# A change to a kernel

A Trainium2 kernel in raw Bass for eight cores. Each change is traced through the code before it is run; then its result is given, and at the end why.

## The inputs

From the reference program:

~~~python
D_MODEL = 1024
BATCH = 8
SEQ = 4096
DEPTH = 1
CHUNK = 64
Q_BLOCK = 128
N_MEM = 256
HEAD_DIM = 64
A_HEADS = 4
A_QK_DIM = HEAD_DIM
A_V_DIM = 2 * HEAD_DIM
B_HEADS = 8
B_DIM = HEAD_DIM
B_LEFT_CHUNKS = 8
B_BAND = B_LEFT_CHUNKS + 1
REL_CLIP = 128
C_HEADS = 4
C_DIM = 128
D_FF = 2816
ROPE_THETA = 10000.0
EPS = 1e-6
NEG = -1e30
N_BRANCH = 3
A_Q = A_HEADS * 2 * A_QK_DIM
A_V = A_HEADS * A_V_DIM
B_W = B_HEADS * B_DIM
C_W = C_HEADS * C_DIM
BRANCH_W = 512
IN_COLS = 2 * A_Q + A_V + 3 * B_W + C_W
def setup_inputs(seed: int = 0) -> dict:
    key = jax.random.key(seed)
    ks = iter(jax.random.split(key, 40))
    L, D, F = DEPTH, D_MODEL, D_FF
    def w(shape, fan_in):
        return jax.random.normal(next(ks), shape, jnp.float32) * (fan_in ** -0.5)
    def gain(shape):
        return 1.0 + 0.01 * jax.random.normal(next(ks), shape, jnp.float32)
    def small(shape, s):
        return s * jax.random.normal(next(ks), shape, jnp.float32)
    return {
        "x": jax.random.normal(next(ks), (BATCH, SEQ, D), jnp.float32),
        "mem": jax.random.normal(next(ks), (BATCH, N_MEM, D), jnp.float32),
        "ffn1_norm": gain((L, D)),
        "ffn1_wg": w((L, D, F), D),
        "ffn1_wu": w((L, D, F), D),
        "ffn1_wd": w((L, F, D), F),
        "mix_norm": gain((L, D)),
        "w_in": w((L, D, IN_COLS), D),
        "a_q_norm": gain((L, A_QK_DIM)),
        "a_k_norm": gain((L, A_QK_DIM)),
        "a_lambda": small((L, 4, A_QK_DIM), 0.1),
        "a_sub_norm": gain((L, A_V_DIM)),
        "b_q_norm": gain((L, B_DIM)),
        "b_k_norm": gain((L, B_DIM)),
        "b_rel_bias": small((L, B_HEADS, 2 * REL_CLIP + 1), 0.1),
        "mem_norm": gain((L, D)),
        "w_mem_kv": w((L, D, 2 * C_W), D),
        "c_q_norm": gain((L, C_DIM)),
        "c_k_norm": gain((L, C_DIM)),
        "w_gate": w((L, D, N_BRANCH * D), D),
        "b_gate": small((L, N_BRANCH * D), 0.01),
        "w_branch": w((L, N_BRANCH, BRANCH_W, D), BRANCH_W),
        "w_out": w((L, D, D), D),
        "ffn2_norm": gain((L, D)),
        "ffn2_wg": w((L, D, F), D),
        "ffn2_wu": w((L, D, F), D),
        "ffn2_wd": w((L, F, D), F),
        "final_norm": gain((L, D)),
    }
~~~

## The kernel

This version passes the check below. Parts that the changes do not touch are left out, as marked.

~~~python
import math
from contextlib import ExitStack
import numpy as np
import concourse.bass as bass
import concourse.mybir as mybir
from concourse.bass_utils import run_bass_kernel_spmd
F32 = mybir.dt.float32
BF16 = mybir.dt.bfloat16
AF = mybir.ActivationFunctionType
ALU = mybir.AluOpType
AX = mybir.AxisListType.X
D = 1024
SEQ = 4096
NMEM = 256
DFF = 2816
NFC = DFF // 128
T = 512
EPS = 1e-6
NSLOT = 4
SLOTW = 4096
LA = 6
LAMBDA_INIT = 0.8 - 0.6 * math.exp(-0.3 * 0)
PV_FFN1, PV_MIX, PV_FFN2, PV_FIN, PV_MEMN = 0, 8, 16, 24, 32
PV_BG = 40
PV_AQ, PV_AK, PV_ASUB, PV_BQ, PV_BK, PV_CQ, PV_CK = 64, 65, 66, 67, 68, 69, 70
PV_SUBROW = 72
PV_LAM = 200
AVW = 130
BVW = 66
NPV = PV_LAM + 256
CM_INV1024, CM_BD64, CM_C128, CM_ONES, CM_IDENT, CM_ROT, CM_MASKA, CM_ONESL, CM_ONESR, CM_SEL0, CM_SEL1 = range(11)
NCM = 11
NEG = -30000.0
SM_NEGLAM, SM_GSUB, SM_EPS, SM_ONE = 0, 1, 2, 8
CSCALE = 128.0 ** -0.5
# ... lines 36 to 64 left out
UNITS, UOFF, WALLW = build_units()
# ... lines 66 to 105 left out
    def colmajor(v):
        return v.reshape(8, 128).T
# ... lines 108 to 162 left out
    def then_inc(self, sem, value=1):
        return self
    def wait_ge(self, sem, value):
        return self
    def matmul(self, *a, **k):
        return self
    def activation(self, *a, **k):
        return self
    def copy(self, *a, **k):
        return self
    def mul(self, *a, **k):
        return self
    def tensor_tensor(self, *a, **k):
        return self
    def scalar_tensor_tensor(self, *a, **k):
        return self
    def tensor_scalar(self, *a, **k):
        return self
    def tensor_copy(self, *a, **k):
        return self
    def reciprocal(self, *a, **k):
        return self
    def reduce_sum(self, *a, **k):
        return self
    def memset(self, *a, **k):
        return self
    def dma_start(self, *a, **k):
        return self
class Waits:
    def __init__(self, e):
        self.e = e
        self.seen = {}
    def wait_ge(self, name, sem, value):
        if value > self.seen.get(name, 0):
            self.seen[name] = value
            self.e.wait_ge(sem, value)
# ... lines 199 to 214 left out
    def sig(self, name, *key):
        n = self.count[name] = self.count.get(name, 0) + 1
        assert self.dry or self.value[(name, *key)] == n
        self.value[(name, *key)] = n
        return self._sem(name), 1
# ... lines 220 to 224 left out
    def at(self, name, *key):
        return name, self._sem(name), (self.value.get((name, *key), 1) if self.dry else self.value[(name, *key)])
    def vacant(self, key, bank):
        b, n = self.need[bank]
        self.bank[key] = (bank, self.tenants[bank])
        self.tenants[bank] += 1
        self.need[bank] = (bank, self.tenants[bank])
        return f"free{b}", self._sem(f"free{b}"), n
# ... lines 233 to 237 left out
    def filled(self, key):
        return self.sig(f"full{self.bank[key][0]}", key)
    def full(self, key):
        return self.at(f"full{self.bank[key][0]}", key)
    def release(self, key):
        return self._sem(f"free{self.bank[key][0]}"), 1
    def released(self, key):
        b, n = self.bank.get(key, (0, 0))
        return f"free{b}", self._sem(f"free{b}"), n + 1
class Rotation:
    def __init__(self, banks):
        self.n = 0
        self.over(banks)
    def over(self, banks):
        self.banks = list(banks)
        return self
    def take(self):
        b = self.banks[self.n % len(self.banks)]
        self.n += 1
        return b
JOBS = [(nm, 2 * g + i) for g in range(2) for nm in ("bv", "av") for i in range(2)]
JOBS += [(nm, i) for nm in ("ak", "aq", "bk", "bq", "cq") for i in range(4)]
ROPED = ("ak", "aq")
TOKEN_MAJOR = ("av", "bv")
FM = [i for i, (nm, _) in enumerate(JOBS) if nm not in TOKEN_MAJOR]
RP = [i for i, (nm, _) in enumerate(JOBS) if nm in ROPED]
JOB = {j: i for i, j in enumerate(JOBS)}
JOB_CM = {"ak": CM_BD64, "aq": CM_BD64, "bk": CM_BD64, "bq": CM_BD64, "cq": CM_C128}
JOB_PV = {"ak": PV_AK, "aq": PV_AQ, "bk": PV_BK, "bq": PV_BQ, "cq": PV_CQ}
def build_program(S=SEQ, debug=False):
    NT = S // T
    NKB = S // 128
    nc = bass.Bass("TRN2", target_bir_lowering=False)
    xT = nc.dram_tensor("xT", [D, S], F32, kind="ExternalInput").ap()
    memT = nc.dram_tensor("memT", [D, NMEM], F32, kind="ExternalInput").ap()
    wall = nc.dram_tensor("wall", [128, WALLW], F32, kind="ExternalInput").ap()
    pvec_d = nc.dram_tensor("pvec", [128, NPV], F32, kind="ExternalInput").ap()
    cmat_d = nc.dram_tensor("cmat", [128, NCM * 128], F32, kind="ExternalInput").ap()
    cos_d = nc.dram_tensor("cosT", [128, S], F32, kind="ExternalInput").ap()
    sin_d = nc.dram_tensor("sinT", [128, S], F32, kind="ExternalInput").ap()
    btab_d = nc.dram_tensor("btab", [128, 8, 640], F32, kind="ExternalInput").ap()
    outT = nc.dram_tensor("outT", [D, S], F32, kind="ExternalOutput").ap()
    scr = nc.dram_tensor("scr", [128, WALLW], BF16, kind="Internal").ap()
    es = ExitStack()
    def sb(name, shape, dt):
        return es.enter_context(nc.sbuf_tensor(name, shape, dt))
    akT = sb("akT", [128, 4, S], BF16)
    avc = sb("avc", [128, NKB, 4, AVW], BF16)
    bkT = sb("bkT", [128, 4, 1024], BF16)
    bvc = sb("bvc", [128, 8, 8, BVW], BF16)
    x_sb = sb("x_sb", [128, 8, T], F32)
    hT = sb("hT", [128, 8, T], BF16)
    U = sb("U", [128, 24, T], BF16)
    wring = sb("wring", [128, NSLOT, SLOTW], BF16)
    cos_sb = sb("cos_sb", [128, T], F32)
    sin_sb = sb("sin_sb", [128, T], F32)
    BT = sb("BT", [128, 8, 640], BF16)
    mkT = sb("mkT", [128, 4, NMEM], BF16)
    mvc = sb("mvc", [128, 2, 4, AVW], BF16)
    cm = sb("cm", [128, NCM, 128], BF16)
    pv = sb("pv", [128, PV_LAM], F32)
    sm = sb("sm", [128, 16], F32)
    smb = sb("smb", [128, 24], F32)
    asm = sb("asm", [128, 48], F32)
    sqh = sb("sqh", [128, 2, T], BF16)
    ftmp = sb("ftmp", [128, 6, T], F32)
    etmp = sb("etmp", [128, 6, T], BF16)
    qn = sb("qn", [128, 2, T], BF16)
    psall = es.enter_context(nc.psum_tensor("psall", [128, 8, 512], F32))
    ps = [psall[:, i, :] for i in range(8)]
    def hid(fc):
        return U[:, fc, :]
    def C(i, m=128):
        return cm[:, i, 0:m]
    def aqT(h):
        return U[:, h, :]
    def bqT(c):
        return U[:, 4 + c, :]
    def cqT(h):
        return U[:, 8 + h, :]
    def oT(n, k):
        return U[:, 12 + 4 * n + k, :]
    def yT(k):
        return U[:, k, :]
    lamv = ftmp[:, 1, 0:256]
    ERING, BLAG = 7, 3
    def a_exp(n, comp):
        k = 2 * (n % ERING) + comp
        return etmp[:, k, :] if k < 6 else U[:, 10 + k, :]
    def b_exp(n):
        k = n % ERING
        return etmp[:, 2 * k:2 * k + 2, :] if k < 3 else U[:, 2 * k - 6:2 * k - 4, :] if k < 5 else U[:, 2 * k + 10:2 * k + 12, :]
    def a_weighted(t):
        nkb = 4 * t + 4
        plan, done = [], 0
        for n in range(4 * nkb):
            now = []
            if done % nkb == 0 and done > 0 and n - done < 4:
                plan.append(now)
                continue
            if n - done >= 2:
                now.append(done)
                done += 1
                if n - done >= 2 and done % nkb and n % 2 == 0:
                    now.append(done)
                    done += 1
            plan.append(now)
        plan[-1] += range(done, 4 * nkb)
        return plan
    Uf = U[:, 8:24, :].bitcast(F32).rearrange("p (k a) c -> p k (a c)", a=2)
    xflat = x_sb[:, :, :].rearrange("p a b -> p (a b)")
    rn = ftmp[:, 5, :]
    eps_ap = sm[:, SM_EPS:SM_EPS + 1]
    oraw = ftmp[:, 0:3, :].rearrange("p a b -> p (a b)")[:, 0:1032].rearrange("p (a c) -> p a c", c=129)
    odiff = ftmp[:, 5, :].rearrange("p (a c) -> p a c", c=128)
    osqr = oraw[:, 0:4, 0:128]
    onorm = sqh[:, 0, :].rearrange("p (a c) -> p a c", c=128)
    brec = [asm[:, 16 + 8 * k:24 + 8 * k].rearrange("p (a b) -> p a b", a=2) for k in range(2)]
    crec = [asm[:, 32 + 4 * k:36 + 4 * k].rearrange("p (a b) -> p a b", a=2) for k in range(2)]
    gsub_row = pv[:, PV_SUBROW:PV_SUBROW + 128]
    etf = etmp[:, :, :].rearrange("p (a b) c -> p a (b c)", b=2).bitcast(F32)
    one_ap = sm[:, SM_ONE:SM_ONE + 1]
    def gain(col):
        return pv[:, col:col + 1]
    def xnext(kc):
        return ftmp[:, 3 + kc, :] if kc < 2 else etf[:, kc - 2, :] if kc < 5 else ftmp[:, kc - 5, :]
    def xnext_sq(kc):
        return (qn, sqh)[kc % 4 // 2][:, kc % 2, :]
    def job_dst(t, nm, i):
        if nm == "ak":
            return akT[:, i, t * T:(t + 1) * T]
        if nm == "aq":
            return aqT(i)
        if nm == "bk":
            return bkT[:, i, (t % 2) * T:(t % 2) * T + T]
        if nm == "bq":
            return bqT(i)
        if nm == "cq":
            return cqT(i)
        if nm == "av":
            return avc[:, t * 4 + i, :, 0:128]
        return bvc[:, (t * 4 + i) % 8, :, 0:64]
    per_tile = [f"ffn1_up{i}" for i in range(11)] + [f"ffn1_dn{dc}" for dc in range(8)]
    per_tile += ["in_bv", "in_av", "in_ak", "in_aq", "in_bk", "in_bq", "in_cq"]
    for dc in range(8):
        per_tile.append(f"gate{dc}")
        if dc % 2 == 0:
            per_tile.append(f"br{dc // 2}")
    per_tile += ["wo0", "wo1"]
    per_tile += [f"ffn2_up{i}" for i in range(11)] + [f"ffn2_dn{dc}" for dc in range(8)]
    UIDX = {nm: k for k, (nm, w) in enumerate(UNITS)}
    UOFF["mem"] = (0, 2 * 8 * NMEM)
    stream = []
    for t in range(NT):
        for nm in per_tile:
            if t == 0 and nm == "ffn1_dn3":
                stream.append((t, "mem"))
            if t == 0 and nm == "in_bv":
                stream += [(t, "mk"), (t, "mv")]
            stream.append((t, nm))
    place = {u: i for i, u in enumerate(stream)}
    unit_end = {}
    def home(nm):
        return UIDX[nm] % 5
    def is_cast(i):
        t, nm = stream[i]
        return nm != "mem" and (nm in ("mk", "mv") or t <= home(nm))
    def is_kept(i):
        t, nm = stream[i]
        return nm not in ("mem", "mk", "mv") and t == home(nm) and t + 1 < NT
    i_mem = place[0, "mem"]
    memx = wring[:, i_mem % NSLOT, :].bitcast(F32).rearrange("p (k s) -> p k s", k=8)
    memh = etmp[:, 0:4, :].rearrange("p a (b s) -> p (a b) s", b=2)
    memsq = [w[:, :, :].rearrange("p a (b s) -> p (a b) s", b=2) for w in (qn, sqh)]
    V = Values()
    sig, dsig, at = V.sig, V.dsig, V.at
    vacant, beside, filled, full, release, released = V.vacant, V.beside, V.filled, V.full, V.release, V.released
    NORM_GAIN = (PV_FFN1, PV_MIX, PV_FFN2, PV_FIN)
    def b_blocks(t):
        return list(range(max(0, 4 * t - 4), 4 * t + 4))
# ... lines 418 to 420 left out
    def b_order(t):
        return [(cc, j) for cc in range(4) for j in b_blocks(t)]
    def half(hf):
        return slice(256 * hf, 256 * hf + 256)
# ... lines 425 to 428 left out
    WO_GROUPS = [(dc, hf) for hf in range(2) for dc in range(8)]
    def bank_of(key):
        return ps[V.bank[key][0]]
    def tick(tails):
        for g in list(tails):
            if next(g, "end") == "end":
                tails.remove(g)
    def landed(i):
        return at(("cast" if is_cast(i) else "w") + str(i % NSLOT), i)
# ... lines 438 to 443 left out
    def pe_program(e):
# ... lines 445 to 452 left out
        def Wv(i, off, n):
            return wring[:, i % NSLOT, off:off + n]
# ... lines 455 to 488 left out
        def memory():
            nb = Rotation(range(6))
            i, iv = unit("mk"), unit("mv")
            for step in range(6):
                if step < 4:
                    key = ("mk", step)
                    q.wait_ge(*vacant(key, b := nb.take()))
                    for kc in range(8):
                        q.wait_ge(*at("mh", kc))
                        mm = e.matmul(ps[b][:, 0:NMEM], Wv(i, (step * 8 + kc) * 128, 128), memh[:, kc, :],
                                      start=(kc == 0), stop=(kc == 7))
                    mm.then_inc(*filled(key))
                else:
                    key = ("mv", step - 4)
                    q.wait_ge(*vacant(key, b := nb.take()))
                    for kc in range(8):
                        mm = e.matmul(ps[b][:, :], memh[:, kc, (step - 4) * 128:(step - 3) * 128], Wv(iv, kc * 512, 512),
                                      start=(kc == 0), stop=(kc == 7))
                    mm.then_inc(*filled(key))
                if step >= 2:
                    h = step - 2
                    key = ("mkst", h)
                    q.wait_ge(*vacant(key, b := nb.take()))
                    q.wait_ge(*at("mksq", h))
                    e.matmul(ps[b][:, 0:NMEM], C(CM_C128), sqh[:, h % 2, 0:NMEM], start=True, stop=True).then_inc(*filled(key))
            unit_end[i] = ("mk", 3)
            unit_end[iv] = ("mv", 1)
        def ffn(t, f):
            nb = Rotation(range(7))
            first = 0
            if f == 2:
                slots = [unit("ffn2_up0"), unit("ffn2_up1")]
                banks = [nb.take() for _ in range(6)]
                for hf in range(2):
                    for fc in range(3):
# ... lines 524 to 539 left out
            for fc in range(first, NFC):
                if fc % 2 == 0:
                    i = unit(f"ffn{f}_up{fc // 2}")
                for part in range(2):
                    key = ("gu"[part], t, f, fc)
                    q.wait_ge(*vacant(key, b := nb.take()))
                    for kc in range(8):
                        if f == 1:
# ... lines 548 to 552 left out
                if f == 1 and fc == 0 and t > 0:
                    q.wait_ge(*at("xsq", t - 1, 3, 7))
                    stat_mm(t - 1, 3, 7, U[:, 23, :])
            nb.over(range(5 if t == 0 and f == 1 else 6))
            slots, before = {}, None
            for dc, hf in down_groups(f):
# ... lines 559 to 564 left out
                cols = slice(0, T) if hf is None else half(hf)
                q.wait_ge(*vacant(key, b := nb.take()))
                for fc in range(NFC):
                    q.wait_ge(*released(("u", t, f, fc)))
# ... lines 569 to 589 left out
        def projections(t):
            nb = Rotation(range(8))
            slot = {}
            for step in range(len(JOBS) + 2):
                if step < len(JOBS):
                    nm, ci = JOBS[step]
                    if ci == 0:
                        slot[nm] = unit(f"in_{nm}")
                    i = slot[nm]
                    key = ("pj", t, step)
                    q.wait_ge(*vacant(key, b := nb.take()))
                    for kc in range(8):
                        q.wait_ge(*at("h", t, 1, kc, int(nm not in TOKEN_MAJOR or ci >= 2)))
                        if nm in TOKEN_MAJOR:
                            mm = e.matmul(ps[b][:, :], hT[:, kc, ci * 128:(ci + 1) * 128], Wv(i, kc * 512, 512),
                                          start=(kc == 0), stop=(kc == 7))
                        else:
                            mm = e.matmul(ps[b][:, :], Wv(i, (ci * 8 + kc) * 128, 128), hT[:, kc, :],
                                          start=(kc == 0), stop=(kc == 7))
                    mm.then_inc(*filled(key))
                    unit_end[i] = key
                if step == 0 and t > 0:
                    stat_group(t, 1, 7, 1)
                if step - 1 in FM:
                    key = ("hs", t, step - 1)
                    q.wait_ge(*vacant(key, b := nb.take()))
                    q.wait_ge(*at("hsq", t, step - 1))
                    e.matmul(ps[b][:, :], C(JOB_CM[JOBS[step - 1][0]]), sqh[:, FM.index(step - 1) % 2, :],
                             start=True, stop=True).then_inc(*filled(key))
                if step - 2 in RP:
                    key = ("rt", t, step - 2)
                    q.wait_ge(*vacant(key, b := nb.take()))
                    q.wait_ge(*released(("pj", t, step - 2)))
                    e.matmul(ps[b][:, :], C(CM_ROT), qn[:, RP.index(step - 2) % 2, :],
                             start=True, stop=True).then_inc(*filled(key))
        def a_tail(t, h, nb):
            for _ in range(11 if h < 3 else 13):
                yield
            key = ("otr", t, h)
            q.wait_ge(*vacant(key, b := nb.take()))
            q.wait_ge(*at("onorm", t, h))
            for qb in range(4):
                mm = e.matmul(ps[b][:, qb * 128:qb * 128 + 128], onorm[:, qb, :], C(CM_IDENT), start=(qb == 0),
                              stop=(qb == 3), skip_group_check=True)
            mm.then_inc(*filled(key))
            yield
        def attention_a(t, tails, nb):
            nkb = 4 * t + 4
            order = [(h, j) for h in range(4) for j in range(nkb)]
            q.wait_ge(*at("vones"))
            def weighted(n):
                h, j = order[n]
                qb0 = max(j - 4 * t, 0)
                if j == 0:
                    q.wait_ge(*vacant(("ao", t, h, 0), 0))
                    q.wait_ge(*beside(("ao", t, h, 0), 1))
                    q.wait_ge(*vacant(("ao", t, h, 1), 2))
                if j >= 4 * t:
                    q.wait_ge(*released(("pj", t, JOB["av", j - 4 * t])))
                for comp in range(2):
                    E = a_exp(n, comp)
                    q.wait_ge(*released(("aS", t, h, j, comp)))
                    for qb in range(qb0, 4):
                        g = 4 * comp + qb
                        mm = e.matmul(ps[g // 3][:, (g % 3) * 129:(g % 3) * 129 + 129], E[:, qb * 128:qb * 128 + 128],
                                      avc[:, j, h, 0:129], start=(j == 0 and g % 3 == 0), stop=(j == nkb - 1),
                                      skip_group_check=True)
                mm.then_inc(*sig("apv", t, h, j))
            plan = a_weighted(t)
            for n, (h, j) in enumerate(order):
                q.wait_ge(*at("rope", t, JOB["aq", h]))
                q.wait_ge(*at("rope", t, JOB["ak", h]))
                c0 = max(j - 4 * t, 0) * 128
                diag = j >= 4 * t
                bs = []
                for comp in range(2):
                    q.wait_ge(*vacant(("aS", t, h, j, comp), b := nb.take()))
                    bs.append(b)
                for comp in range(2):
                    rows = slice(comp * 64, comp * 64 + 64)
                    mm = e.matmul(ps[bs[comp]][:, c0:T], akT[rows, h, j * 128:(j + 1) * 128], aqT(h)[rows, c0:T],
                                  start=True, stop=not diag, skip_group_check=True)
                    if diag:
                        mm = e.matmul(ps[bs[comp]][:, c0:c0 + 128], C(CM_IDENT), C(CM_MASKA), start=False,
                                      stop=True, skip_group_check=True)
                    mm.then_inc(*filled(("aS", t, h, j, comp)))
                for w in plan[n]:
                    weighted(w)
                tick(tails)
                if j == nkb - 1:
                    while tails:
                        tick(tails)
                    g = a_tail(t, h, nb if h < 3 else Rotation((3,)))
                    next(g)
                    tails.append(g)
        def turn(key, bank, src, ready):
            q.wait_ge(*ready)
            q.wait_ge(*vacant(key, bank))
            for qb in range(4):
                mm = e.matmul(ps[bank][:, qb * 128:qb * 128 + 128], src[:, qb * 128:qb * 128 + 128], C(CM_IDENT),
                              start=(qb == 0), stop=(qb == 3), skip_group_check=True)
            mm.then_inc(*filled(key))
        def b_tail(t, cc):
            for _ in range(10):
                yield
            turn(("btr", t, cc), (cc % 2) * 2, qn[:, cc % 2, :], released(("bO", t, cc)))
            yield
        def attention_b(t, tails):
            nb = Rotation((4, 6))
            order = b_order(t)
            q.wait_ge(*at("bones"))
            def weighted(n):
                cc, j = order[n]
                qlo, qhi, _, _ = b_cols(t, j)
                bo = (cc % 2) * 2
                if j == order[0][1]:
                    q.wait_ge(*vacant(("bO", t, cc), bo))
                    q.wait_ge(*beside(("bO", t, cc), bo + 1))
                q.wait_ge(*released(("pj", t, JOB["bv", 3])))
                q.wait_ge(*at("bE", t, cc, j))
                for half in range(2):
                    for qb in range(qlo, qhi + 1):
                        o = (qb - 4 * t) * 65
                        mm = e.matmul(ps[bo + half][:, o:o + 65], b_exp(n)[:, half, (qb - qlo) * 128:(qb - qlo) * 128 + 128],
                                      bvc[:, j % 8, 2 * cc + half, 0:65], start=(j == order[0][1] and qb == qlo),
                                      stop=(j == order[-1][1]), skip_group_check=True)
                mm.then_inc(*sig("bpv", t, cc, j))
            for n, (cc, j) in enumerate(order):
                _, _, c0, c1 = b_cols(t, j)
                key = ("bS", t, cc, j)
                q.wait_ge(*released(("pj", t, JOB["bq", cc])))
                q.wait_ge(*released(("pj", t, JOB["bk", cc])))
                q.wait_ge(*vacant(key, b := nb.take()))
                q.wait_ge(*beside(key, b + 1))
                for half in range(2):
                    rows = slice(half * 64, half * 64 + 64)
                    mm = e.matmul(ps[b + half][:, 0:c1 - c0], bkT[rows, cc, (j % 8) * 128:(j % 8 + 1) * 128],
                                  bqT(cc)[rows, c0:c1], start=True, stop=True)
                mm.then_inc(*filled(key))
                tick(tails)
                tick(tails)
                if cc == 0 and j == order[-1][1]:
                    while tails:
                        tick(tails)
                if n >= BLAG:
                    weighted(n - BLAG)
                if j == order[-1][1]:
                    g = b_tail(t, cc)
                    next(g)
                    tails.append(g)
            for n in range(len(order) - BLAG, len(order)):
                weighted(n)
        def attention_c(t, tails):
            nb = Rotation((4, 5, 6, 7))
            q.wait_ge(*at("mones"))
            q.wait_ge(*released(("mv", 1)))
            for step in range(6):
                if step < 4:
                    h = step
                    q.wait_ge(*released(("pj", t, JOB["cq", h])))
                    q.wait_ge(*released(("mk", h)))
                    for mb in range(2):
                        key = ("cS", t, h, mb)
                        q.wait_ge(*vacant(key, b := nb.take()))
                        e.matmul(ps[b][:, :], mkT[:, h, mb * 128:(mb + 1) * 128], cqT(h),
                                 start=True, stop=True).then_inc(*filled(key))
                if step == 0:
                    while tails:
                        tick(tails)
                if 1 <= step < 5:
                    h = step - 1
                    bo = (h % 2) * 2
                    q.wait_ge(*vacant(("cO", t, h), bo))
                    q.wait_ge(*beside(("cO", t, h), bo + 1))
                    for mb in range(2):
                        q.wait_ge(*released(("cS", t, h, mb)))
                        for qb in range(4):
                            mm = e.matmul(ps[bo + qb // 2][:, (qb % 2) * 129:(qb % 2) * 129 + 129],
                                          etmp[:, (2 * h + mb) % 6, qb * 128:qb * 128 + 128], mvc[:, mb, h, 0:129],
                                          start=(mb == 0 and qb % 2 == 0), stop=(mb == 1), skip_group_check=True)
                        mm.then_inc(*sig("cpv", t, h, mb))
                if step >= 2:
                    h = step - 2
                    turn(("ctr", t, h), (h % 2) * 2, qn[:, h % 2, :], released(("cO", t, h)))
        def gates(t):
            nb = Rotation(range(7))
            for dc in range(8):
                i = unit(f"gate{dc}")
                if dc % 2 == 0:
                    ib = unit(f"br{dc // 2}")
                for n in range(3):
                    key = ("pg", t, dc, n)
                    q.wait_ge(*vacant(key, b := nb.take()))
                    for kc in range(8):
                        mm = e.matmul(ps[b][:, :], Wv(i, (n * 8 + kc) * 128, 128), hT[:, kc, :],
                                      start=(kc == 0), stop=(kc == 7))
                    mm.then_inc(*filled(key))
                unit_end[i] = key
                for n in range(3):
                    key = ("pb", t, dc, n)
                    q.wait_ge(*vacant(key, b := nb.take()))
                    for kc in range(4):
                        if n == 0:
                            q.wait_ge(*released(("otr", t, kc)))
                        else:
                            q.wait_ge(*released((("btr", "ctr")[n - 1], t, kc)))
                        mm = e.matmul(ps[b][:, :], Wv(ib, (((dc % 2) * 3 + n) * 4 + kc) * 128, 128), oT(n, kc),
                                      start=(kc == 0), stop=(kc == 3))
                    mm.then_inc(*filled(key))
                unit_end[ib] = key
            nb.over(range(6))
            slots, before = [unit("wo0"), unit("wo1")], None
            for dc, hf in WO_GROUPS:
                key = ("po", t, dc, hf)
                q.wait_ge(*vacant(key, b := nb.take()))
                for kc in range(8):
                    q.wait_ge(*at("y", t, kc))
                    mm = e.matmul(ps[b][:, half(hf)], Wv(slots[dc // 4], ((dc % 4) * 8 + kc) * 128, 128),
                                  yT(kc)[:, half(hf)], start=(kc == 0), stop=(kc == 7))
                mm.then_inc(*filled(key))
                unit_end[slots[dc // 4]] = key
                if before is not None:
                    stat_group(t, 2, *before)
                before = (dc, hf)
        q.wait_ge(*at("cm"))
        for t in range(NT):
            if t == 0:
                for kc in range(8):
                    q.wait_ge(*at("x0sq" + "ad"[kc % 2], t, kc))
                    stat_mm(t, 0, kc, U[:, kc, :])
            ffn(t, 1)
            if t == 0:
                memory()
            projections(t)
            tails, nb = [], Rotation((3, 4, 5, 6, 7))
            attention_a(t, tails, nb)
            attention_b(t, tails)
            attention_c(t, tails)
            gates(t)
            ffn(t, 2)
    def act_program(e):
        q = Waits(e)
        def setup():
            q.wait_ge(*at("lamsum", 1))
            e.activation(out=sm[:, 6:8], in_=sm[:, 4:6], func=AF.Exp).then_inc(*sig("lamexp"))
        def rstd(out, p, key, name, *event):
            e.activation(out=out, in_=p, func=AF.Ln, bias=eps_ap, scale=1.0).then_inc(*release(key))
            q.wait_ge(*released(key))
            e.activation(out=out, in_=out, func=AF.Exp, scale=-0.5).then_inc(*sig(name, *event))
        def memory_norm():
            q.wait_ge(*full(("ms",)))
            rstd(rn[:, 0:NMEM], bank_of(("ms",))[:, 0:NMEM], ("ms",), "mr")
        def memory_square():
            q.wait_ge(*landed(i_mem))
            for g in range(2):
                e.activation(out=memsq[g], in_=memx[:, 4 * g:4 * g + 4, :],
                             func=AF.Square, scale=1.0).then_inc(*sig("msq", g))
        def memory():
            for step in range(5):
                if step < 4:
                    h = step
                    q.wait_ge(*full(("mk", h)))
                    if h >= 2:
                        q.wait_ge(*full(("mkst", h - 2)))
                    e.activation(out=sqh[:, h % 2, 0:NMEM], in_=bank_of(("mk", h))[:, 0:NMEM], func=AF.Square,
                                 scale=1.0).then_inc(*sig("mksq", h))
                if step >= 1:
                    h = step - 1
                    q.wait_ge(*full(("mkst", h)))
                    if h >= 2:
                        q.wait_ge(*released(("mk", h - 2)))
                    rstd(ftmp[:, h % 2, 0:NMEM], bank_of(("mkst", h))[:, 0:NMEM], ("mkst", h), "mkr", h)
            for mb in range(2):
                q.wait_ge(*full(("mv", mb)))
                e.copy(out=mvc[:, mb, :, 0:128],
                       in_=bank_of(("mv", mb))[:, :].rearrange("p (a c) -> p a c", c=128)).then_inc(*release(("mv", mb)))
        def x_square(t, n, dc, key):
            q.wait_ge(*released(key))
            if n == 1 and dc >= 2:
                q.wait_ge(*at("statmm", t, n, dc - 2, 1))
            elif dc >= 2:
                q.wait_ge(*at("statmm", t, n, dc - 2))
            e.activation(out=U[:, 22 + dc % 2, :], in_=x_sb[:, dc, :], func=AF.Square,
                         scale=1.0).then_inc(*sig("xsq", t, n, dc))
        def x_square_half(t, n, dc, hf, key):
            q.wait_ge(*released(key))
            if dc >= 2:
                q.wait_ge(*at("statmm", t, n, dc - 2, hf))
            e.activation(out=U[:, 22 + dc % 2, half(hf)], in_=x_sb[:, dc, half(hf)], func=AF.Square,
                         scale=1.0).then_inc(*sig("xsq", t, n, dc, hf))
        def norm_half(t, n, hf):
            key = ("st", t, n, hf)
            q.wait_ge(*full(key))
            if n == 2:
                q.wait_ge(*at("h", t, 1, 7, 1))
            elif t > 0:
                q.wait_ge(*at("h", t - 1, 3, 7))
            else:
                q.wait_ge(*at("h", t, 0, 7))
            rstd(rn[:, half(hf)], bank_of(key)[:, 0:256], key, "r", t, n, hf)
        def norm(t, n):
            key = ("st", t, n)
            q.wait_ge(*full(key))
# ... lines 893 to 943 left out
        def projections(t):
            for step in range(len(JOBS) + 1):
                if step < len(JOBS):
                    nm, ci = JOBS[step]
                    key = ("pj", t, step)
                    q.wait_ge(*full(key))
                    if nm == "av":
                        e.copy(out=job_dst(t, nm, ci),
                               in_=bank_of(key)[:, :].rearrange("p (a c) -> p a c", c=128)).then_inc(*release(key))
                    elif nm == "bv":
                        e.copy(out=job_dst(t, nm, ci),
                               in_=bank_of(key)[:, :].rearrange("p (a c) -> p a c", c=64)).then_inc(*release(key))
                    else:
                        m = FM.index(step)
                        if m >= 2:
                            q.wait_ge(*full(("hs", t, FM[m - 2])))
                        e.activation(out=sqh[:, m % 2, :], in_=bank_of(key)[:, :], func=AF.Square,
                                     scale=1.0).then_inc(*sig("hsq", t, step))
                if step - 1 in FM:
                    m = FM.index(step - 1)
                    q.wait_ge(*full(("hs", t, step - 1)))
                    if m >= 2:
                        q.wait_ge(*released(("pj", t, FM[m - 2])))
                    rstd(ftmp[:, m % 2, :], bank_of(("hs", t, step - 1))[:, :], ("hs", t, step - 1), "hr", t, step - 1)
        def a_tail(t, h):
            for _ in range(8 if h < 3 else 5):
                yield
            q.wait_ge(*at("oss", t, h))
            e.activation(out=asm[:, 12:16], in_=asm[:, 8:12], func=AF.Ln, bias=eps_ap,
                         scale=1.0 / 128).then_inc(*sig("oln", t, h))
            q.wait_ge(*at("oln", t, h))
            e.activation(out=asm[:, 12:16], in_=asm[:, 12:16], func=AF.Exp, scale=-0.5).then_inc(*sig("or", t, h))
            yield
        def attention_a(t, tails):
            nkb = 4 * t + 4
            for h in range(4):
                for j in range(nkb):
                    c0 = max(j - 4 * t, 0) * 128
                    if h * nkb + j >= ERING:
                        ph, pj = divmod(h * nkb + j - ERING, nkb)
                        q.wait_ge(*at("apv", t, ph, pj))
                    for comp in range(2):
                        key = ("aS", t, h, j, comp)
                        q.wait_ge(*full(key))
                        e.activation(out=a_exp(h * nkb + j, comp)[:, c0:T], in_=bank_of(key)[:, c0:T],
                                     func=AF.Exp, scale=0.125).then_inc(*release(key))
                    tick(tails)
                    if t == 0 and h >= 2:
                        hb = 4 * h - 8 + j
                        q.wait_ge(*at("btmask", 1))
                        bexp = e.activation(out=BT[:, hb, :], in_=BT[:, hb, :], func=AF.Exp, scale=1.0)
                        if hb == 7:
                            bexp.then_inc(*sig("btexp"))
                while tails:
                    tick(tails)
                g = a_tail(t, h)
                next(g)
                tails.append(g)
        def attention_b(t, tails):
            order = b_order(t)
            for n, (cc, j) in enumerate(order):
                _, _, c0, c1 = b_cols(t, j)
                key = ("bS", t, cc, j)
                if n >= ERING:
                    q.wait_ge(*at("bpv", t, *order[n - ERING]))
                q.wait_ge(*full(("bS", t, cc, j)))
                b = V.bank[key][0]
                e.activation(out=b_exp(n)[:, :, 0:c1 - c0], in_=psall[:, b:b + 2, 0:c1 - c0], func=AF.Exp,
                             scale=0.125).then_inc(*release(key))
                tick(tails)
                tick(tails)
                if cc == 0 and j == order[-1][1]:
                    while tails:
                        tick(tails)
        def attention_c(t):
            for h in range(4):
                for mb in range(2):
                    key = ("cS", t, h, mb)
                    if h == 3:
                        q.wait_ge(*at("cpv", t, 0, mb))
                    q.wait_ge(*full(key))
                    e.activation(out=etmp[:, (2 * h + mb) % 6, :], in_=bank_of(key)[:, :], func=AF.Exp,
                                 scale=CSCALE).then_inc(*release(key))
        def gates(t):
            for dc in range(8):
                for n in range(3):
                    key = ("pg", t, dc, n)
                    gf = ftmp[:, n, :]
                    q.wait_ge(*full(key))
                    e.activation(out=gf, in_=bank_of(key)[:, :], func=AF.Exp, bias=smb[:, dc * 3 + n:dc * 3 + n + 1],
                                 scale=-1.0).then_inc(*release(key))
                    q.wait_ge(*released(key))
                    e.activation(out=gf, in_=gf, func=AF.Ln, bias=one_ap, scale=1.0).then_inc(*sig("gate2", t, dc, n))
                    if dc >= 2:
                        q.wait_ge(*at("y", t, dc - 2))
                    q.wait_ge(*at("gate2", t, dc, n))
                    e.activation(out=etmp[:, (dc * 3 + n) % 6, :], in_=gf, func=AF.Exp,
                                 scale=-1.0).then_inc(*sig("gate3", t, dc, n))
            for dc, hf in WO_GROUPS:
                x_square_half(t, 2, dc, hf, ("po", t, dc, hf))
                if dc == 7:
                    norm_half(t, 2, hf)
        setup()
        for t in range(NT):
# ... lines 1048 to 1057 left out
            tails = []
            attention_a(t, tails)
            attention_b(t, tails)
            attention_c(t)
            gates(t)
            ffn(t, 2)
    def dve_program(e):
# ... lines 1065 to 1097 left out
        def memory():
            for h in range(4):
                q.wait_ge(*at("mkr", h))
                e.scalar_tensor_tensor(out=mkT[:, h, :], in0=bank_of(("mk", h))[:, 0:NMEM], scalar=gain(PV_CK),
                                       in1=ftmp[:, h % 2, 0:NMEM], op0=ALU.mult,
                                       op1=ALU.mult).then_inc(*release(("mk", h)))
# ... lines 1104 to 1113 left out
                dst = hT[:, kc, :] if n < 3 else Uf[:, kc, :]
                src = xnext(kc) if n == 0 and t > 0 else x_sb[:, kc, :]
                e.scalar_tensor_tensor(out=dst, in0=src, scalar=gain(NORM_GAIN[n] + kc), in1=rn,
                                       op0=ALU.mult, op1=ALU.mult).then_inc(*sig("h", t, n, kc))
        def ffn(t, f):
            for fc in range(NFC):
                sg = ftmp[:, fc % 3, :]
                kg, ku = ("g", t, f, fc), ("u", t, f, fc)
                q.wait_ge(*at("sig3", t, f, fc))
                e.tensor_tensor(out=sg, in0=sg, in1=bank_of(kg)[:, :], op=ALU.mult).then_inc(*release(kg))
                q.wait_ge(*full(ku))
                q.wait_ge(*released(kg))
                if f == 1 and fc in (8, 16) and t > 0:
                    q.wait_ge(*at(f"st{fc // 16}", t - 1))
                e.tensor_tensor(out=hid(fc), in0=sg, in1=bank_of(ku)[:, :], op=ALU.mult).then_inc(*release(ku))
                if f == 1 and t > 0 and 1 <= fc <= 3:
                    norm(t - 1, 3, range(8)[3 * fc - 3:3 * fc])
            for dc, hf in down_groups(f):
                key = ("dn", t, f, dc) if hf is None else ("dn", t, f, dc, hf)
                cols = slice(0, T) if hf is None else half(hf)
                q.wait_ge(*full(key))
                if f == 1 and t > 0:
                    q.wait_ge(*at(f"xl{dc // 4}", t))
                e.scalar_tensor_tensor(out=x_sb[:, dc, cols], in0=bank_of(key)[:, cols], scalar=0.5, in1=x_sb[:, dc, cols],
                                       op0=ALU.mult, op1=ALU.add).then_inc(*release(key))
                if t == 0 and (dc, hf) == (5, 0):
                    memory_norm()
                if hf == 1:
                    for kc in range(8)[4 * dc - 20:4 * dc - 16]:
                        norm_half(t, 1, 0, [kc])
                if f == 2 and t + 1 < NT and 3 <= dc <= 5:
                    norm(t + 1, 0, range(8)[3 * dc - 9:3 * dc - 6])
            if f == 1:
                norm_half(t, 1, 1)
            elif t + 1 == NT:
                norm(t, 3)
        def projections(t):
            for step in range(len(JOBS) + 2):
                if step - 1 in FM:
                    nm, ci = JOBS[step - 1]
                    m = FM.index(step - 1)
                    key = ("pj", t, step - 1)
                    dst = job_dst(t, nm, ci)
                    if nm in ROPED:
                        k = RP.index(step - 1)
                        dst = qn[:, k % 2, :]
                        if k >= 2:
                            q.wait_ge(*full(("rt", t, RP[k - 2])))
                            q.wait_ge(*at("t1", t, RP[k - 2]))
                    q.wait_ge(*at("hr", t, step - 1))
                    e.scalar_tensor_tensor(out=dst, in0=bank_of(key)[:, :], scalar=gain(JOB_PV[nm]),
                                           in1=ftmp[:, m % 2, :], op0=ALU.mult, op1=ALU.mult).then_inc(*release(key))
                if step - 2 in RP:
                    i = step - 2
                    nm, ci = JOBS[i]
                    t1, t2 = ftmp[:, 2 + RP.index(i) % 2, :], ftmp[:, 4, :]
                    key = ("rt", t, i)
                    q.wait_ge(*at("sin", t))
                    q.wait_ge(*full(key))
                    if RP.index(i) >= 1:
                        q.wait_ge(*at("rope", t, RP[RP.index(i) - 1]))
                    e.tensor_tensor(out=t2, in0=bank_of(key)[:, :], in1=sin_sb[:, :], op=ALU.mult).then_inc(*release(key))
                    q.wait_ge(*at("t1", t, i))
                    q.wait_ge(*released(key))
                    e.tensor_tensor(out=job_dst(t, nm, ci), in0=t1, in1=t2, op=ALU.add).then_inc(*sig("rope", t, i))
        def a_tail(t, h):
            q.wait_ge(*at("apv", t, h, 4 * t + 3))
            e.tensor_copy(out=oraw[:, 0:6, :].rearrange("p (a b) c -> p a (b c)", a=2),
                          in_=psall[:, 0:2, 0:387]).then_inc(*release(("ao", t, h, 0)))
            e.tensor_copy(out=oraw[:, 6:8, :].rearrange("p b c -> p (b c)"),
                          in_=ps[2][:, 0:258]).then_inc(*release(("ao", t, h, 1)))
            for x in range(2):
                q.wait_ge(*released(("ao", t, h, x)))
            if h == 3:
                yield
            e.reciprocal(out=asm[:, 0:8], in_=oraw[:, :, 128]).then_inc(*sig("orec", t, h))
            q.wait_ge(*at("orec", t, h))
            e.tensor_scalar(out=asm[:, 4:8], in0=asm[:, 4:8], scalar1=sm[:, SM_NEGLAM:SM_NEGLAM + 1], scalar2=None,
                            op0=ALU.mult).then_inc(*sig("olam", t, h))
            q.wait_ge(*at("olam", t, h))
            e.tensor_tensor(out=oraw[:, :, 0:128], in0=oraw[:, :, 0:128],
                            in1=asm[:, 0:8].unsqueeze(2).to_broadcast([128, 8, 128]), op=ALU.mult).then_inc(*sig("osc", t, h))
            if h == 3:
                yield
            q.wait_ge(*at("osc", t, h))
            e.tensor_tensor(out=odiff, in0=oraw[:, 0:4, 0:128], in1=oraw[:, 4:8, 0:128],
                            op=ALU.add).then_inc(*sig("od", t, h))
            if h == 3:
                yield
            q.wait_ge(*at("od", t, h))
            e.tensor_tensor(out=osqr, in0=odiff, in1=odiff, op=ALU.mult).then_inc(*sig("osq", t, h))
            q.wait_ge(*at("osq", t, h))
            e.reduce_sum(out=asm[:, 8:12], in_=osqr, axis=AX).then_inc(*sig("oss", t, h))
            for _ in range(9 if h < 3 else 4):
                yield
            q.wait_ge(*at("or", t, h))
            for qb in range(4):
                if qb == 2 and h == 3:
                    yield
                mm = e.scalar_tensor_tensor(out=onorm[:, qb, :], in0=odiff[:, qb, :], scalar=asm[:, 12 + qb:13 + qb],
                                            in1=gsub_row, op0=ALU.mult, op1=ALU.mult)
            mm.then_inc(*sig("onorm", t, h))
            yield
            yield
            yield
            key = ("otr", t, h)
            q.wait_ge(*full(key))
            e.tensor_copy(out=oT(0, h), in_=bank_of(key)[:, :]).then_inc(*release(key))
            yield
        def attention_a(t, tails):
            for h in range(4):
                for j in range(4 * t + 4):
                    tick(tails)
                while tails:
                    tick(tails)
                if t == 0 and h == 0:
                    mask_bias()
                g = a_tail(t, h)
                next(g)
                tails.append(g)
        def b_tail(t, cc):
            for _ in range(4):
                yield
            key = ("bO", t, cc)
            bo = V.bank[key][0]
            q.wait_ge(*at("bpv", t, cc, 4 * t + 3))
            pair = psall[:, bo:bo + 2, 0:260].rearrange("p h (a c) -> p h a c", c=65)
            rec = brec[cc % 2]
            e.reciprocal(out=rec, in_=pair[:, :, :, 64]).then_inc(*sig("brec", t, cc))
            q.wait_ge(*at("brec", t, cc))
            if cc >= 2:
                q.wait_ge(*full(("btr", t, cc - 2)))
            e.tensor_tensor(out=qn[:, cc % 2, :].rearrange("p (a h c) -> p h a c", a=4, h=2), in0=pair[:, :, :, 0:64],
                            in1=rec.unsqueeze(3).to_broadcast([128, 2, 4, 64]), op=ALU.mult).then_inc(*release(key))
            yield
            yield
            yield
            yield
            yield
            key = ("btr", t, cc)
            q.wait_ge(*full(key))
            e.tensor_copy(out=oT(1, cc), in_=bank_of(key)[:, :]).then_inc(*release(key))
            yield
        def attention_b(t, tails):
            order = b_order(t)
            q.wait_ge(*at("btexp"))
            for n, (cc, j) in enumerate(order):
                qlo, qhi, c0, c1 = b_cols(t, j)
                E = b_exp(n)[:, :, 0:c1 - c0]
                q.wait_ge(*released(("bS", t, cc, j)))
                e.tensor_tensor(out=E, in0=E, in1=BT[:, 2 * cc:2 * cc + 2, (qlo - j) * 128:(qhi - j + 1) * 128],
                                op=ALU.mult).then_inc(*sig("bE", t, cc, j))
                tick(tails)
                tick(tails)
                if j == order[-1][1]:
                    while cc == 0 and tails:
                        tick(tails)
                    g = b_tail(t, cc)
                    next(g)
                    tails.append(g)
        def attention_c(t, tails):
            while tails:
                tick(tails)
            for step in range(6):
                if 1 <= step < 5:
                    h = step - 1
                    key = ("cO", t, h)
                    bo = V.bank[key][0]
                    q.wait_ge(*at("cpv", t, h, 1))
                    pair = psall[:, bo:bo + 2, 0:258].rearrange("p g (a c) -> p g a c", c=129)
                    rec = crec[h % 2]
                    e.reciprocal(out=rec, in_=pair[:, :, :, 128]).then_inc(*sig("crec", t, h))
                    q.wait_ge(*at("crec", t, h))
                    q.wait_ge(*full(("ctr", t, h - 2) if h >= 2 else ("btr", t, 2 + h)))
                    e.tensor_tensor(out=qn[:, h % 2, :].rearrange("p (g a c) -> p g a c", g=2, a=2),
                                    in0=pair[:, :, :, 0:128], in1=rec.unsqueeze(3).to_broadcast([128, 2, 2, 128]),
                                    op=ALU.mult).then_inc(*release(key))
                if step >= 2:
                    key = ("ctr", t, step - 2)
                    q.wait_ge(*full(key))
                    e.tensor_copy(out=oT(2, step - 2), in_=bank_of(key)[:, :]).then_inc(*release(key))
        def gates(t):
            fa, fb = ftmp[:, 3, :], ftmp[:, 4, :]
            for dc in range(8):
                for n in range(3):
                    key = ("pb", t, dc, n)
                    q.wait_ge(*at("gate3", t, dc, n))
                    q.wait_ge(*full(key))
                    if n == 0 and dc >= 1:
                        q.wait_ge(*at("y", t, dc - 1))
                    if n == 2:
                        q.wait_ge(*at("ysum", t, dc))
                    e.tensor_tensor(out=(fa, fb, fb)[n], in0=etmp[:, (dc * 3 + n) % 6, :], in1=bank_of(key)[:, :],
                                    op=ALU.mult).then_inc(*release(key))
                    if n == 1:
                        q.wait_ge(*released(("pb", t, dc, 0)))
                        q.wait_ge(*released(key))
                        e.tensor_tensor(out=fa, in0=fa, in1=fb, op=ALU.add).then_inc(*sig("ysum", t, dc))
                q.wait_ge(*released(key))
                e.tensor_tensor(out=yT(dc), in0=fa, in1=fb, op=ALU.add).then_inc(*sig("y", t, dc))
            for dc, hf in WO_GROUPS:
                key = ("po", t, dc, hf)
                q.wait_ge(*full(key))
                e.tensor_tensor(out=x_sb[:, dc, half(hf)], in0=bank_of(key)[:, half(hf)], in1=x_sb[:, dc, half(hf)],
                                op=ALU.add).then_inc(*release(key))
                if hf == 1 and dc >= 2:
                    norm_half(t, 2, 0, [dc - 2])
            norm_half(t, 2, 0, [6, 7])
            norm_half(t, 2, 1)
        setup()
        for t in range(NT):
# ... lines 1325 to 1334 left out
            tails = []
            attention_a(t, tails)
            attention_b(t, tails)
            attention_c(t, tails)
            gates(t)
# ... lines 1340 to 1438 left out
    for name in V.names:
        V.sem[name] = es.enter_context(nc.semaphore(f"s_{name}"))
    block = es.enter_context(nc.Block())
    @block.tensor
    def _(e):
        pe_program(e)
    @block.scalar
    def _(e):
        act_program(e)
    @block.vector
    def _(e):
        dve_program(e)
    @block.gpsimd
    def _(e):
        pool_program(e)
    @block.sync
    def _(e):
        sp_program(e)
    es.close()
    return nc
def make_core_inputs(inputs, b, S=SEQ, shared=None):
# ... lines 1460 to 1465 left out
def make_shared(inputs, S=SEQ):
# ... lines 1467 to 1476 left out
def kernel(**inputs):
    x = np.asarray(inputs["x"])
    B, S, _ = x.shape
# ... lines 1480 to 1488 left out
~~~

## The check

Each version is built for the chip and then run in the instruction-level simulator with its race detector on. The run must end, and the outputs must be finite and agree with the reference within bounds. A version can fail by a data race, a semaphore race, a deadlock, NaN or inf, wrong values, a read of memory that it has not written, or a refusal by the build. The simulator fills memory that was never written with NaN and refuses most reads of bytes that still belong to an earlier tile.

## Change 1, to the kernel above

~~~diff
--- before.py
+++ after.py
@@ -325,7 +325,7 @@
         k = 2 * (n % ERING) + comp
         return etmp[:, k, :] if k < 6 else U[:, 10 + k, :]
     def b_exp(n):
-        k = n % ERING
+        k = (n + 3) % ERING
         return etmp[:, 2 * k:2 * k + 2, :] if k < 3 else U[:, 2 * k - 6:2 * k - 4, :] if k < 5 else U[:, 2 * k + 10:2 * k + 12, :]
     def a_weighted(t):
         nkb = 4 * t + 4
@@ -342,7 +342,7 @@
                     now.append(done)
                     done += 1
             plan.append(now)
-        plan[-1] += range(done, 4 * nkb)
+        plan[-1] += range(done, 4 * nkb - 2)
         return plan
     Uf = U[:, 8:24, :].bitcast(F32).rearrange("p (k a) c -> p k (a c)", a=2)
     xflat = x_sb[:, :, :].rearrange("p a b -> p (a b)")
@@ -682,6 +682,7 @@
                     g = a_tail(t, h, nb if h < 3 else Rotation((3,)))
                     next(g)
                     tails.append(g)
+            return weighted, len(order) - 2
         def turn(key, bank, src, ready):
             q.wait_ge(*ready)
             q.wait_ge(*vacant(key, bank))
@@ -694,7 +695,7 @@
                 yield
             turn(("btr", t, cc), (cc % 2) * 2, qn[:, cc % 2, :], released(("bO", t, cc)))
             yield
-        def attention_b(t, tails):
+        def attention_b(t, tails, a_weighted_step, a_last):
             nb = Rotation((4, 6))
             order = b_order(t)
             q.wait_ge(*at("bones"))
@@ -726,6 +727,8 @@
                     mm = e.matmul(ps[b + half][:, 0:c1 - c0], bkT[rows, cc, (j % 8) * 128:(j % 8 + 1) * 128],
                                   bqT(cc)[rows, c0:c1], start=True, stop=True)
                 mm.then_inc(*filled(key))
+                if n < 2:
+                    a_weighted_step(a_last + n)
                 tick(tails)
                 tick(tails)
                 if cc == 0 and j == order[-1][1]:
@@ -822,8 +825,8 @@
                 memory()
             projections(t)
             tails, nb = [], Rotation((3, 4, 5, 6, 7))
-            attention_a(t, tails, nb)
-            attention_b(t, tails)
+            last = attention_a(t, tails, nb)
+            attention_b(t, tails, *last)
             attention_c(t, tails)
             gates(t)
             ffn(t, 2)
@@ -1177,6 +1180,8 @@
                     q.wait_ge(*released(key))
                     e.tensor_tensor(out=job_dst(t, nm, ci), in0=t1, in1=t2, op=ALU.add).then_inc(*sig("rope", t, i))
         def a_tail(t, h):
+            if h == 3:
+                yield
             q.wait_ge(*at("apv", t, h, 4 * t + 3))
             e.tensor_copy(out=oraw[:, 0:6, :].rearrange("p (a b) c -> p a (b c)", a=2),
                           in_=psall[:, 0:2, 0:387]).then_inc(*release(("ao", t, h, 0)))
~~~

### Trace

1. Hunks in diff order.
 - `b_exp`: slot becomes `(n + 3) % ERING`; touches etmp, U0-3, U20-23.
 - `a_weighted`: final `range` ends at `4 * nkb - 2`.
 - PE `attention_a`: returns `weighted, len(order) - 2`.
 - `attention_b`: takes the closure and index; after the scores of n = 0 and n = 1 it runs A's last two value products (etmp/U reads, banks 0-2, semaphore apv).
 - The PE call site passes the pair through.
 - DVE `a_tail`: one more `yield` for h == 3, ahead of the apv wait.

2. Does the plan hold each n below N-2 once, N = 4·nkb? An append in the loop needs `n - done >= 2` with n ≤ N-1, so the largest appended value is N-3 and done ends at most N-2. At t = 0, N = 16: at n = 15, done = 12 and 12 % 4 == 0 with 15-12 < 4, so `continue`; then range(12, 14) adds 12 and 13. The deferred 14 and 15 complete the set. At t = 7 the same bound leaves 126 and 127. Nothing is doubled or lost.

3. Names and order. `a_weighted_step(a_last + n)` calls A's closure, whose `order` is A's own. The deferred pair has j = nkb-2 and nkb-1, never 0 since nkb ≥ 4, so the ao vacancy was already taken by an earlier call. The `sig("apv", ...)` calls keep their n order, so counts keep their values. ACT's latest apv wait is n-7 = N-8, which is in the plan.

4. Ring overlap: where do the deferred products read? `a_exp` slots 0-2 are etmp pairs, slots 3-6 are U16-17, 18-19, 20-21, 22-23.
 - t=0: n = 14, 15 read etmp 0-3.
 - t=1: 30, 31 read etmp 4-5 and U16-17.
 - t=2: 46, 47 read U18-21.
 - t=3: 62, 63 read U22-23 and etmp 0-1.
 - t=6: 110, 111 read U20-23.
 - t=7: 126, 127 read etmp 0-3.

 New B slots: n=0 is k=3, U0-1; n=1 is k=4, U2-3; n=2 is U20-21; n=3 is U22-23; n=4, 5, 6 are the etmp pairs; n=7 returns to U0-1.

5. Can ACT's exp overwrite an A weight tile before PE has read it? ACT waits `full(("bS", t, cc, j))`. PE order is now bS0, w(N-2), bS1, w(N-1), bS2. So full(bS0) covers neither deferred product and full(bS1) covers only the first. Writes under those two waits go to U0-3, disjoint from every A slot. From n=2, full(bS2) comes after both products; the Trainium skill's TensorE page states that MATMULs start and complete in program order. Without the `+ 3` etmp 0-1 would have been exposed; with it this closes.

6. U0-3 also hold aqT(0..3). Their readers are A's QK matmuls, `aqT(h)[rows, c0:T]`, all issued before bS0, so full(bS0) covers them. bqT is U4-7 and is untouched. From n=7, `at("bpv", t, *order[n - ERING])` guards reuse: n=7 waits bpv 0, and (n+3) preserves distance seven. Slot 3 at n=0 has no earlier B tenant.

7. Other tenants. oT(1, cc) is U16-19: DVE writes it after full btr, which PE issues well after w(N-1) in queue order. oT(2, h) is U20-23, written after ctr, behind all B products. Attention C writes etmp under full(cS), issued after the last B `weighted`. The changed residue of the final B tiles is therefore harmless.

8. PSUM. B scores use pairs 4-5 and 6-7; the deferred products accumulate in 0-2, with `start` only at j == 0. A score's start=True clears only its own bank, so the A sums survive. The first B product comes at n=3 and waits `vacant(("bO", t, 0), 0)`, i.e. DVE's ao release. bO cc=1 takes banks 2 and 3 behind ao part 1 and otr. DVE's copies of banks 0-2 wait the last apv, and PE writes those banks again only after the release.

9. Deadlock: bS0 before w(N-2)? bS0 needs banks 4-5 free, which are released by ACT's A exps; those wait at most apv N-8. w(N-2) and w(N-1) wait only aS releases from the same exps. bS1 likewise needs only 6-7. So the last apv arrives without DVE help.

10. DVE's yield. Formerly `next(g)` at the end of attention A waited the last apv. That would sit ahead of bE0; with the yield the wait falls in the first tick after bE0. bE0 needs ACT's exp of bS0, which needs only PE's bS0. Tick 1: apv, copies, ao release. Tick 2: reciprocal, lambda, scale. Tick 3 (n=1): odiff. Tick 4: square and oss. ACT's h=3 tail has five yields: next, two ticks at n=0, two at n=1; so it waits oss at n=2, after its exps 0-2. DVE reaches oss needing the last apv and bS1 released. No cycle.

11. DVE waits "or" at tick 8, n=3, one tick later than before; ACT emits it at n=2. onorm then falls at tick 9 (n=4). The otr wait falls at tick 12 (n=5), while PE issues otr at its tick 13, n=6. Could PE be blocked by DVE there? Before that PE needs bE0..bE2 and ao for its products at n=3..5, all given by DVE at n ≤ 2, and the scores need only ACT releases. ACT has no bpv wait until n=7. PE reaches otr, finds onorm, and DVE goes on.

12. t = 0 has four blocks, so cc=0 ends at n=3 and all sides drain. PE: bS3, then drains to otr, waiting onorm, before its first B product. DVE at n=3 after bE3: tick 8 waits or (already issued at ACT n=2), the drain emits onorm, then waits otr. Bank 3 for otr waits only an aS release. Both finish; B product 0 follows with ao released at DVE tick 1.

13. Shared scratch for the later tail: oraw is ftmp 0-2, odiff ftmp 5, onorm sqh 0, asm 0-15. Printed B and C code uses etmp, qn and asm 16-39, so no overlap; gates write ftmp only after C, behind otr in DVE order and behind PE's pg. The left-out pool program, norm helpers and `b_cols` are not guessed at. h=2's onorm is consumed by otr, drained before h=3's tail, as PE's `while tails` shows.

14. Weighing: no fault was found. The riskiest access is ACT's exp of n=0 and n=1 while A's last weight tiles are unread; it is closed by `k = (n + 3) % ERING`, which sends them to U0-3, and by full(bS2) for the rest. The second risk is the DVE tail's wait, closed by the yield and step 11. The forecast is that the version will pass.

Verdict before the run: it passes the check (chance of passing: 90 in 100).

### Result

The version passed the check. It also gave the right result on a Trainium2 chip.

## Why change 1 passed

A near version failed with a data race:

~~~text
RaceCondition: Single-core race (core 0)
WRITE(etmp) without proper synchronization with prior op READ(etmp) which is PE instruction #1083, but this WRITE is only synchronized with PE instructions through #1082.
Prior Instruction I-1407 :  PE Matmult out=[dt.float32@psall_set+258:[[4096, 128], [1, 129]]] in=[dt.bfloat16@avc_set+1430:[[16640, 128], [1, 129]], dt.bfloat16@etmp_set+256:[[3072, 128], [1, 128]]] start_tensor_calc=False stop_tensor_calc=False tile_size=(128, 128) tile_position=(0, 0) 
[cut]
~~~

From that version to this one:

~~~diff
--- before.py
+++ after.py
@@ -326,5 +326,5 @@
         return etmp[:, k, :] if k < 6 else U[:, 10 + k, :]
     def b_exp(n):
-        k = n % ERING
+        k = (n + 3) % ERING
         return etmp[:, 2 * k:2 * k + 2, :] if k < 3 else U[:, 2 * k - 6:2 * k - 4, :] if k < 5 else U[:, 2 * k + 10:2 * k + 12, :]
     def a_weighted(t):
~~~

The change delays PE's last two A value products until after the B scores of n = 0 and n = 1. ACT's exp of n = 0 waits only `full(("bS", t, cc, j))`, and PE signals that before it reads the A tiles of N-2 and N-1. The line that keeps this safe is `k = (n + 3) % ERING`: the first two B tiles go to U0-1 and U2-3, which no A slot uses and whose last readers, A's QK matmuls, precede bS0. From n = 2, full(bS2) follows both products, and the Trainium skill's TensorE page states that matmuls complete in program order.

The near version has `k = n % ERING`, so B's n = 0 lands in etmp 0-1. At t = 0 the product n = 14 (h = 3, j = 2, slot 0) reads those tiles. The message fits it exactly: avc offset 2·520 + 3·130 = 1430, etmp column 256 (qb = 2), output column 258 of bank 0. It reports the write as synchronized through #1082, while the read is #1083. The printed part does not name the writer. By the code, the read is the first matmul of product 14 and the matmul PE issues just before it is the last of bS0, so the write is ordered only by full(bS0); the first write to those tiles under that wait is ACT's exp of bS0.

The trace in hindsight. Step 5 decided it, with step 4's slots.

Step 9 is false: "bS0 needs banks 4-5 free, which are released by ACT's A exps", "bS1 likewise" and "the last apv arrives without DVE help". At t = 0 head 2's otr is take 34 (counted from 0), so bank 7 (34 % 5 = 4) waits DVE's copy before bS1, and w(15) follows bS1. At t = 1 it is take 66, bank 4, before bS0. Step 11's "the scores need only ACT releases" misses the same copy for bS0 and bS1. There is still no cycle: DVE drains that tail inside `attention_a`, before head 3's apv wait.

The pass settles, for the check, the doubt over left-out `b_cols`, the pool program and the norm helpers.

To carry over. When a reader's last matmuls are moved past the next phase's first signals, list which tiles those signals let another engine overwrite, and check that the next phase's first slots avoid them until a signal follows the moved reads.
